# A change to a kernel

A Trainium2 kernel in Tile for eight cores. Each change is traced through the code before it is run; then its result is given, and at the end why.

## The inputs

From the reference program:

~~~python
D_MODEL = 1024
BATCH = 1
SEQ = 1024
DEPTH = 1
CHUNK = 64
D_MIX = D_MODEL
POOL_WIDTH = D_MIX // 2
POOL_WINDOWS = (2, 4, 8, 16)
POOL_GROUPS = len(POOL_WINDOWS)
POOL_CH = POOL_WIDTH // POOL_GROUPS
HEAD_DIM = 64
N_Q_HEADS = (D_MIX - POOL_WIDTH) // HEAD_DIM
N_KV_HEADS = 2
Q_PER_KV = N_Q_HEADS // N_KV_HEADS
WINDOW = 128
N_WIN_CHUNKS = WINDOW // CHUNK
D_FF = 4 * D_MODEL
Q_WIDTH = N_Q_HEADS * HEAD_DIM
KV_WIDTH = N_KV_HEADS * HEAD_DIM
IN_WIDTH = POOL_WIDTH + Q_WIDTH + 2 * KV_WIDTH
NORM_EPS = 1e-6
MASK_VALUE = -1e30
kernel_name = "hybrid_pool_swa_sink_alibi_trunk"
_drawn_inputs = setup_float32
def setup_float32(seed: int = 0) -> dict:
    key = jax.random.key(0)
    ks = jax.random.split(key, 12)
    f32 = jnp.float32
    x = jax.random.normal(ks[0], (BATCH, SEQ, D_MODEL), f32)
    norm1_g = 1.0 + 0.05 * jax.random.normal(ks[1], (DEPTH, D_MODEL), f32)
    w_in = jax.random.normal(ks[2], (DEPTH, D_MODEL, IN_WIDTH), f32) * D_MODEL ** -0.5
    pool_w = jax.random.normal(ks[3], (DEPTH, POOL_GROUPS, POOL_CH, POOL_CH), f32) * POOL_CH ** -0.5
    pool_scale = 1.0 + 0.1 * jax.random.normal(ks[4], (DEPTH, POOL_WIDTH), f32)
    q_norm_g = 1.0 + 0.05 * jax.random.normal(ks[5], (DEPTH, HEAD_DIM), f32)
    k_norm_g = 1.0 + 0.05 * jax.random.normal(ks[6], (DEPTH, HEAD_DIM), f32)
    sinks = 0.5 * jax.random.normal(ks[7], (DEPTH, N_Q_HEADS), f32)
    w_out = jax.random.normal(ks[8], (DEPTH, D_MIX, D_MODEL), f32) * D_MIX ** -0.5
    norm2_g = 1.0 + 0.05 * jax.random.normal(ks[9], (DEPTH, D_MODEL), f32)
    w_up = jax.random.normal(ks[10], (DEPTH, D_MODEL, D_FF), f32) * D_MODEL ** -0.5
    w_down = jax.random.normal(ks[11], (DEPTH, D_FF, D_MODEL), f32) * D_FF ** -0.5
    return {"x": x, "norm1_g": norm1_g, "w_in": w_in, "pool_w": pool_w,
            "pool_scale": pool_scale, "q_norm_g": q_norm_g, "k_norm_g": k_norm_g,
            "sinks": sinks, "w_out": w_out, "norm2_g": norm2_g,
            "w_up": w_up, "w_down": w_down}
def setup_float32(seed=0):
    import zlib
    import numpy as np
    out = dict(_drawn_inputs(seed))
    spreads = {}
    factors = {'q_norm_g': 7.525, 'k_norm_g': 7.373, 'sinks': 8.0}
    for name, (base, spread) in spreads.items():
        noise = np.random.default_rng([zlib.crc32(name.encode()), seed]).standard_normal(out[name].shape)
        drawn = base * np.exp(spread * noise) if base else spread * noise
        out[name] = __import__('jax').numpy.asarray(drawn.astype(out[name].dtype))
    for name, factor in factors.items():
        out[name] = (out[name] * factor).astype(out[name].dtype)
    return out
def setup_inputs():
    return {k: jnp.asarray(v).astype(jnp.bfloat16) for k, v in setup_float32(0).items()}
~~~

## The kernel

This version passes the check below.

~~~python
import itertools
import math
import ml_dtypes
import numpy as np
from concourse import bass, mybir
from concourse.libnrt import (
    PhysicalAddress,
    get_dma_mask_from_physical,
    logical_to_physical_core_id,
)
F32 = mybir.dt.float32
BF16 = mybir.dt.bfloat16
ACT = mybir.ActivationFunctionType
ALU = mybir.AluOpType
AX = mybir.AxisListType
POOL = mybir.EngineType.Pool
SP = mybir.EngineType.SP
PE = mybir.EngineType.PE
DVE = mybir.EngineType.DVE
ACTE = mybir.EngineType.Activation
P = 128
D = 1024
KD = D // P
NCORES = 8
ROWS = 128
FF = 1024
NPART = 3
NFB = FF // P
WINDOWS = (2, 4, 8, 16)
EPS = 1e-6
KEYS = 129
CHUNKS = ((0, 256), (256, 256), (512, 256), (768, 256))
NCH = len(CHUNKS)
def input_shard_spec():
    return {
        "w_up": (None, None, ("core_b", "hbm")),
        "w_down": (None, ("core_b", "hbm"), None),
    }
def _bias_table():
    i = np.arange(ROWS)
    j = np.arange(128)
    dist = np.abs((i % 64)[:, None] + 64 - j[None, :]).astype(np.float32)
    tab = np.zeros((NCORES, ROWS, 8, 128), np.float32)
    for h in range(8):
        tab[:, :, h, :] = -(2.0 ** (-(h + 1))) * dist
    tab[0, :64, :, :64] = -1e30
    tab = tab.reshape(NCORES, ROWS, 2, 2, 2, 128).transpose(0, 1, 3, 2, 4, 5)
    ext = np.zeros((NCORES, ROWS, 2, 2, 2, KEYS), np.float32)
    ext[..., :128] = tab
    return ext.reshape(NCORES, ROWS, 8 * KEYS).astype(ml_dtypes.bfloat16)
def _pool_tables():
    own = np.zeros((NCORES, 128, 4, 128), np.float32)
    halo = np.zeros((NCORES, 128, 4, 16), np.float32)
    for r in range(NCORES):
        for g, w in enumerate(WINDOWS):
            for t in range(128):
                tg = r * 128 + t
                cnt = min(tg + 1, w)
                for s in range(t - cnt + 1, t + 1):
                    if s >= 0:
                        own[r, s, g, t] += 1.0 / cnt
                    else:
                        halo[r, 32 * g + 32 + s, g, t] += 1.0 / cnt
                own[r, t, g, t] -= 1.0
    return (
        own.reshape(NCORES, 128, 512).astype(ml_dtypes.bfloat16),
        halo.reshape(NCORES, 128, 64).astype(ml_dtypes.bfloat16),
    )
def _route(arm, rank):
    first = arm.logical - arm.logical % 8
    phys = logical_to_physical_core_id(first + rank, arm.node_id_4, trn_type="TRN2")
    pa = PhysicalAddress.from_phys(phys)
    return pa, get_dma_mask_from_physical(arm.pa.phys, phys)
def kernel(tc, ins, outs):
    nc = tc.nc
    ident_d = nc.inline_tensor(np.eye(128, dtype=ml_dtypes.bfloat16), name="c_ident")
    bias_d = nc.inline_tensor(_bias_table(), name="c_bias")
    own_t, halo_t = _pool_tables()
    pown_d = nc.inline_tensor(own_t, name="c_pown")
    phalo_d = nc.inline_tensor(halo_t, name="c_phalo")
    with (
        tc.sbuf_pool(name="sb", bufs=1) as sb,
        tc.sbuf_pool(name="work", bufs=2) as wk,
        tc.psum_pool(name="ps", bufs=1) as pp,
    ):
        h2p = [sb.tile([P, 1 + j, KD * ROWS], BF16, name=f"h2p{j}") for j in range(2)]
        part_r = [
            [sb.tile([P, w], BF16, name=f"part_r{c}_{j}") for j in range(NPART)] for c, (_, w) in enumerate(CHUNKS)
        ]
        gat = [sb.tile([P, NCORES - 1, w], BF16, name=f"gat{c}") for c, (_, w) in enumerate(CHUNKS)]
        with tc.collective(
            replica_groups=[list(range(NCORES))],
            shared_outs=[h[:] for h in h2p] + [p[:] for pc in part_r for p in pc] + [g[:] for g in gat],
            sems=3 + 2 * NCH,
        ) as cc:
            with tc.manual_schedule(engines={PE, DVE, ACTE, SP, POOL}):
                _body(tc, nc, ins, outs, cc, sb, wk, pp, h2p, part_r, gat, ident_d, bias_d, pown_d, phalo_d)
def _body(tc, nc, ins, outs, cc, sb, wk, pp, h2p, part_r, gat, ident_d, bias_d, pown_d, phalo_d):
    out = outs[0]
    x = ins["x"]
    w_in, pool_w, w_out = ins["w_in"], ins["pool_w"], ins["w_out"]
    w_up, w_down = ins["w_up"], ins["w_down"]
    s_h2 = cc.sems[0:2]
    s_part = cc.sems[2 : 3 + NCH]
    s_g = cc.sems[3 + NCH :]
    def st(shape, dt, name):
        return sb.tile(shape, dt, name=name)
    def bank(b, name):
        return pp.tile([P, 512], F32, tag=f"b{b}", name=name)
    def bankh(b, name):
        return pp.tile([P, 1024], BF16, tag=f"b{b}", name=name)
    mm = nc.tensor.matmul
    tr = nc.tensor.transpose
    nc.scalar.preload_act_table_set("natural_log_exp_and_others")
    warm = st([P, 512], BF16, "warm")
    nc.vector.memset(warm[:], 0.0)
    wps = bank(0, "wps")
    def keep_warm(ps, n):
        for _ in range(n):
            mm(ps[:], warm[:, 0:128], warm[:], start=True, stop=True)
    keep_warm(wps, 9)
    w_in_v = w_in[0].rearrange("(p k) e -> p k e", k=KD)
    kchunks = ((0, 2), (2, 5), (5, 7), (7, 8))
    wqkv = [st([P, b - a, 768], BF16, f"wqkv{i}") for i, (a, b) in enumerate(kchunks)]
    def wq(k):
        for i, (a, b) in enumerate(kchunks):
            if a <= k < b:
                return wqkv[i][:, k - a, :]
    def load_wqkv(i):
        a, b = kchunks[i]
        nc.sync.dma_start(wqkv[i][:], w_in_v[:, a:b, 512:1280])
    ident = st([P, P], BF16, "ident")
    nc.scalar.dma_start(ident[:], ident_d[:, :])
    g1 = st([P, KD], BF16, "g1")
    nc.scalar.dma_start(g1[:], ins["norm1_g"][0].rearrange("(p k) -> p k", k=KD))
    gqb = st([P, 2, 64], BF16, "gqb")
    nc.gpsimd.dma_start(gqb[:, 0, :], ins["q_norm_g"][0].partition_broadcast(P))
    nc.gpsimd.dma_start(gqb[:, 1, :], ins["k_norm_g"][0].partition_broadcast(P))
    load_wqkv(0)
    pid = nc.sync.partition_id()
    xw1 = st([P, D], BF16, "xw1")
    xw0 = st([64, D], BF16, "xw0")
    nc.sync.dma_start(xw1[:], x[0, bass.ds(pid * 128, 128), :])
    nc.sync.dma_start(xw0[:], x[0, bass.ds((pid * 128 + 960) % 1024, 64), :])
    load_wqkv(1)
    load_wqkv(2)
    load_wqkv(3)
    sinkb = st([P, 8], BF16, "sinkb")
    nc.gpsimd.dma_start(sinkb[:], ins["sinks"][0].partition_broadcast(P))
    rowp = st([12, P], BF16, "rowp")
    nc.gpsimd.dma_start(rowp[0:4], ins["pool_scale"][0].rearrange("(g p) -> g p", p=P))
    nc.gpsimd.dma_start(rowp[4:12], ins["norm2_g"][0].rearrange("(g p) -> g p", p=P))
    wu = [st([P, 4, 512], BF16, f"wu{i}") for i in range(2)]
    for i in range(2):
        nc.sync.dma_start(wu[i][:], w_in_v[:, 4 * i : 4 * i + 4, 0:512])
    bias = st([P, 8 * KEYS], BF16, "bias")
    nc.sync.dma_start(bias[:], bias_d[bass.ds(pid, 1), :, :].rearrange("o p f -> (o p) f"))
    pown = st([P, 4, P], BF16, "pown")
    nc.sync.dma_start(pown[:].rearrange("p g t -> p (g t)"), pown_d[bass.ds(pid, 1), :, :].rearrange("o p f -> (o p) f"))
    phalo = st([P, 4, 16], BF16, "phalo")
    nc.sync.dma_start(phalo[:].rearrange("p g t -> p (g t)"), phalo_d[bass.ds(pid, 1), :, :].rearrange("o p f -> (o p) f"))
    poolw = st([P, 4, P], BF16, "poolw")
    nc.sync.dma_start(poolw[:], pool_w[0].rearrange("g c d -> c g d"))
    w_out_v = w_out[0].rearrange("(e p) d -> p e d", p=P)
    wo = [st([P, 4, D], BF16, f"wo{i}") for i in range(2)]
    for i in range(2):
        nc.sync.dma_start(wo[i][:], w_out_v[:, 4 * i : 4 * i + 4, :])
    w_up_v = w_up[0].rearrange("(k p) f -> p k f", p=P)
    wup = [st([P, KD, 256], BF16, f"wup{i}") for i in range(4)]
    for i in range(4):
        nc.sync.dma_start(wup[i][:], w_up_v[:, :, 256 * i : 256 * i + 256])
    g1f = st([P, KD], F32, "g1f")
    nc.vector.tensor_copy(g1f[:], g1[:])
    identf = st([64, 64], F32, "identf")
    nc.vector.tensor_copy(identf[:], ident[0:64, 0:64])
    identr = st([64, 4, 32], F32, "identr")
    nc.vector.tensor_copy(identr[:], ident[0:64, 32:64].unsqueeze(1).to_broadcast([64, 4, 32]))
    xT = st([P, KD, 192], BF16, "xT")
    xw1v = xw1[:].rearrange("s (p k) -> s k p", k=KD)
    xw0v = xw0[:].rearrange("s (p k) -> s k p", k=KD)
    tps = [bankh(1 + c, f"xtp{c}")[:, 0:384].rearrange("p (k s) -> p k s", s=192) for c in range(4)]
    def x_own(c):
        for kk in range(2):
            tr(tps[c][:, kk, 64:192], xw1v[:, 2 * c + kk, :], ident[:])
    def x_halo(c):
        for kk in range(2):
            tr(tps[c][:, kk, 0:64], xw0v[:, 2 * c + kk, :], ident[0:64, 0:64])
    def x_evac(c):
        nc.vector.tensor_tensor(
            xT[:, 2 * c : 2 * c + 2, :], tps[c], g1f[:, 2 * c : 2 * c + 2].unsqueeze(2).to_broadcast([P, 2, 192]), ALU.mult
        )
    ssx = st([P, 1], F32, "ssx")
    ssh = st([64, 1], F32, "ssh")
    sqs = wk.tile([P, D], F32, name="sqs", tag="sqs")
    nc.scalar.activation(sqs[:], xw1[:], ACT.Square, accum_out=ssx[:])
    x_own(0)
    x_own(1)
    x_halo(0)
    x_halo(1)
    for c in (2, 3):
        x_own(c)
        x_halo(c)
    for c in (0, 1, 3):
        x_evac(c)
    for k in (4, 5):
        nc.scalar.activation(xT[:, k, :], tps[2][:, k - 4, :], ACT.Copy, scale=g1f[:, k : k + 1])
    sqs2 = wk.tile([P, D], F32, name="sqs2", tag="sqs")
    nc.scalar.activation(sqs2[0:64], xw0[:], ACT.Square, accum_out=ssh[:])
    sx_ps = bank(0, "sx_ps")
    q_ps = bank(5, "q_ps")
    kv_ps = [bank(6 + W, f"kv_ps{W}") for W in range(2)]
    for k in range(KD):
        f = dict(start=k == 0, stop=k == KD - 1)
        for W in range(2):
            mm(kv_ps[W][:, 0:256], xT[:, k, 64 * W : 64 * W + 128], wq(k)[:, 512:768], **f)
        mm(q_ps[:], xT[:, k, 64:192], wq(k)[:, 0:512], **f)
        if k == 0:
            mm(sx_ps[64:128, 0:1], identf[:], ssx[0:64, :], start=True, stop=True)
        if k == 5:
            mm(sx_ps[:, 1:2], identr[:].rearrange("p a b -> p (a b)"), ssh[:], start=True, stop=True)
    varx = st([P, 3], F32, "varx")
    for dst, src in (
        (varx[:, 1:2], ssx[:]),
        (varx[0:64, 0:1], ssh[:]),
        (varx[64:128, 0:1], sx_ps[64:128, 0:1]),
        (varx[:, 2:3], sx_ps[:, 1:2]),
    ):
        nc.vector.tensor_scalar(dst, src, 1.0 / D, EPS, ALU.mult, ALU.add)
    eps8 = st([P, 8], F32, "eps8")
    nc.vector.tensor_scalar(
        eps8[:, 0:4].rearrange("p (w g) -> p w g", g=2), varx[:, 0:2].unsqueeze(2).to_broadcast([P, 2, 2]), EPS, None, ALU.mult
    )
    nc.vector.tensor_scalar(eps8[:, 4:8], varx[:, 1:2].to_broadcast([P, 4]), EPS, None, ALU.mult)
    rsx = st([P, 3], F32, "rsx")
    lnx = st([P, 3], F32, "lnx")
    nc.scalar.activation(lnx[:], varx[:], ACT.Ln)
    nc.scalar.activation(rsx[:], lnx[:], ACT.Exp, scale=-0.5)
    gqk = st([P, 64], F32, "gqk")
    nc.vector.scalar_tensor_tensor(gqk[:], gqb[:, 0, :], 1.0 / math.sqrt(64.0), gqb[:, 1, :], ALU.mult, ALU.mult)
    colp = st([P, 12], F32, "colp")
    s_ps = [[bank(0, "sA0"), bank(4, "sA1")], None]
    u1_ps = bank(1, "u1_ps")
    u0_ps = bank(2, "u0_ps")
    def bias_mm(a):
        for g in range(2):
            o = (4 * a + 2 * g) * KEYS
            mm(s_ps[a][g][:, 0 : 2 * KEYS], ident[:], bias[:, o : o + 2 * KEYS], start=True, stop=False)
    def u1_mm(k0, k1):
        for k in range(k0, k1):
            mm(u1_ps[:], xT[:, k, 64:192], wu[k // 4][:, k % 4, :], start=k == 0, stop=k == KD - 1)
    def u0_mm(k0, k1):
        for k in range(k0, k1):
            for g in range(4):
                mm(
                    u0_ps[32 * g : 32 * g + 32, 0:128],
                    xT[:, k, 32:64],
                    wu[k // 4][:, k % 4, 128 * g : 128 * g + 128],
                    start=k == 0,
                    stop=k == KD - 1,
                )
    sq8 = st([P, 8, 64], F32, "sq8")
    sqB = st([P, 4, 64], F32, "sqB")
    qsv = q_ps[:].rearrange("p (g a e) -> p a g e", g=2, a=2)
    qv = q_ps[:].rearrange("p (g a t d) -> p a g t d", g=2, a=2, t=2)
    for W in range(2):
        nc.scalar.activation(
            sq8[:, 2 * W : 2 * W + 2, :].rearrange("p g d -> p (g d)"), kv_ps[W][:, 0:128], ACT.Square
        )
    nc.scalar.activation(sq8[:, 4:8, :].rearrange("p (g t) d -> p g (t d)", g=2), qsv[:, 0], ACT.Square)
    nc.scalar.activation(sqB[:].rearrange("p (g t) d -> p g (t d)", g=2), qsv[:, 1], ACT.Square)
    kg = st([P, 4, 64], F32, "kg")
    for W in range(2):
        nc.vector.tensor_tensor(
            kg[:, 2 * W : 2 * W + 2],
            kv_ps[W][:, 0:128].rearrange("p (g d) -> p g d", d=64),
            gqk[:].unsqueeze(1).to_broadcast([P, 2, 64]),
            ALU.mult,
        )
    v = st([P, 2, 128], BF16, "v")
    for W in range(2):
        nc.scalar.activation(v[:, W, :], kv_ps[W][:, 128:256], ACT.Copy, scale=rsx[:, W : W + 1])
    ss8, r8 = st([P, 8], F32, "ss8"), st([P, 8], F32, "r8")
    ssB, rB = st([P, 4], F32, "ssB"), st([P, 4], F32, "rB")
    nc.vector.reduce_sum(ss8[:], sq8[:], axis=AX.X)
    nc.vector.scalar_tensor_tensor(ss8[:], ss8[:], 1.0 / 64, eps8[:], ALU.mult, ALU.add)
    nc.scalar.activation(ss8[:], ss8[:], ACT.Ln)
    nc.scalar.activation(r8[:], ss8[:], ACT.Exp, scale=-0.5)
    nc.vector.reduce_sum(ssB[:], sqB[:], axis=AX.X)
    nc.vector.scalar_tensor_tensor(ssB[:], ssB[:], 1.0 / 64, eps8[:, 4:8], ALU.mult, ALU.add)
    nc.scalar.activation(ssB[:], ssB[:], ACT.Ln)
    nc.scalar.activation(rB[:], ssB[:], ACT.Exp, scale=-0.5)
    kn = st([P, 4, 64], BF16, "kn")
    nc.gpsimd.tensor_tensor(kn[:], kg[:], r8[:, 0:4].unsqueeze(2).to_broadcast([P, 4, 64]), ALU.mult)
    qn = st([P, 4, 2, 64], BF16, "qn")
    for a in range(2):
        for g in range(2):
            rr = (r8[:, 4:8] if a == 0 else rB[:])[:, 2 * g : 2 * g + 2]
            nc.vector.tensor_tensor(
                qn[:, 2 * a : 2 * a + 2, g, :], qv[:, a, g], rr.unsqueeze(2).to_broadcast([P, 2, 64]), ALU.mult
            )
    tk = bankh(7, "tk")
    tq = [bankh(3, "tq0"), bankh(6, "tq1")]
    kT = st([P, 2, P], BF16, "kT")
    qT = [st([P, 2, P], BF16, f"qT{a}") for a in range(2)]
    def q_tr(a):
        for t in range(2):
            tr(tq[a][:, 128 * t : 128 * t + 128], qn[:, 2 * a + t].rearrange("p g d -> p (g d)"), ident[:])
    def s_mm(a):
        for t in range(2):
            for g in range(2):
                for n in range(2):
                    mm(
                        s_ps[a][g][64 * n : 64 * n + 64, KEYS * t : KEYS * t + 128],
                        qT[a][64 * g : 64 * g + 64, t, 64 * n : 64 * n + 64],
                        kT[64 * g : 64 * g + 64, n, :],
                        start=False,
                        stop=t == 1,
                    )
    u1 = st([P, 512], BF16, "u1")
    u0 = st([P, 128], BF16, "u0")
    u1_mm(0, 4)
    u0_mm(0, 4)
    u1_mm(4, 8)
    nc.vector.tensor_copy(
        bias[:].rearrange("p (a g t j) -> p a g t j", a=2, g=2, j=KEYS)[:, :, :, :, 128],
        sinkb[:].rearrange("p (g a t) -> p a g t", g=2, a=2),
    )
    q_tr(0)
    nc.scalar.copy(qT[0][:].rearrange("p t i -> p (t i)"), tq[0][:, 0:256])
    for W in range(2):
        tr(tk[:, 128 * W : 128 * W + 128], kn[:, 2 * W : 2 * W + 2].rearrange("p g d -> p (g d)"), ident[:])
    nc.vector.tensor_copy(kT[:].rearrange("p w j -> p (w j)"), tk[:, 0:256])
    u0_mm(4, 8)
    q_tr(1)
    nc.vector.tensor_copy(qT[1][:].rearrange("p t i -> p (t i)"), tq[1][:, 0:256])
    bias_mm(0)
    s_mm(0)
    nc.scalar.activation(u1[:], u1_ps[:], ACT.Copy, scale=rsx[:, 1:2])
    nc.scalar.activation(u0[:], u0_ps[:, 0:128], ACT.Copy, scale=rsx[:, 2:3])
    pl_ps = bank(3, "pl_ps")
    for g in range(4):
        gs = slice(128 * g, 128 * g + 128)
        mm(pl_ps[:, gs], u1[:, gs], pown[:, g, :], start=True, stop=False)
        mm(pl_ps[:, 128 * g : 128 * g + 16], u0[:], phalo[:, g, :], start=False, stop=True)
    s_ps[1] = [bank(5, "sB0"), bank(7, "sB1")]
    bias_mm(1)
    s_mm(1)
    def stat(name):
        return st([P, 2, 2, 2], F32, name)
    nm, den, rec = stat("nm"), stat("den"), stat("rec")
    pe = st([P, 8, KEYS + 1], BF16, "pe")
    pT = st([P, 8, P], BF16, "pT")
    abT = st([P, 8, P], BF16, "abT")
    pld = st([P, 4, P], BF16, "pld")
    def sm_max(a, g):
        nc.vector.reduce_max(
            nm[:, a, g],
            s_ps[a][g][:, 0 : 2 * KEYS].rearrange("p (t j) -> p t j", j=KEYS),
            axis=AX.X,
            negate=True,
        )
    def sm_exp(a, g):
        for t in range(2):
            nc.scalar.activation(
                pe[:, 4 * a + 2 * g + t, 0:KEYS],
                s_ps[a][g][:, KEYS * t : KEYS * t + KEYS],
                ACT.Exp,
                bias=nm[:, a, g, t : t + 1],
                accum_out=den[:, a, g, t : t + 1],
            )
    sm_max(0, 0)
    sm_max(0, 1)
    sm_exp(0, 0)
    sm_exp(0, 1)
    nc.vector.tensor_copy(pld[:].rearrange("p g t -> p (g t)"), pl_ps[:])
    colps = bankh(6, "colps")
    tr(colps[:, 0:12], rowp[:, :], ident[0:12, 0:12])
    for g in range(2):
        sm_max(1, g)
        sm_exp(1, g)
    nc.vector.tensor_copy(colp[:], colps[:, 0:12])
    pt_ps = bankh(6, "pt_ps")
    x1_cols = ((0, 512), (512, 256), (768, 256))
    x1_ps = [bank(1, "x1_ps0"), bank(2, "x1_ps1")]
    o_ps = bank(4, "o_ps")
    on = st([P, 2, 4, 64], BF16, "on")
    ot_ps = bankh(3, "ot_ps")
    def p_tr(a):
        for i in range(4 * a, 4 * a + 4):
            tr(pt_ps[:, 128 * i : 128 * i + 128], pe[:, i, 0:128], ident[:])
    def pv(a):
        for g in range(2):
            for t in range(2):
                for n in range(2):
                    o = 256 * a + 128 * g + 64 * t
                    mm(
                        o_ps[64 * n : 64 * n + 64, o : o + 64],
                        pT[:, 4 * a + 2 * g + t, 64 * n : 64 * n + 64],
                        v[:, n, 64 * g : 64 * g + 64],
                        start=True,
                        stop=True,
                    )
    def o_norm(a):
        nc.vector.tensor_tensor(
            on[:, a],
            o_ps[:, 256 * a : 256 * a + 256].rearrange("p (h d) -> p h d", d=64),
            rec[:, a].rearrange("p g t -> p (g t)").unsqueeze(2).to_broadcast([P, 4, 64]),
            ALU.mult,
        )
    def o_tr(a):
        for g in range(2):
            o = 256 * a + 128 * g
            tr(ot_ps[:, o : o + 128], on[:, a, 2 * g : 2 * g + 2].rearrange("p t d -> p (t d)"), ident[:])
    def ab_b(a):
        return abT[:, 4:8, :].rearrange("p (g a) i -> p a g i", a=2)[:, a]
    def ot_v(a):
        return ot_ps[:, 256 * a : 256 * a + 256].rearrange("p (g i) -> p g i", g=2)
    def wo_mm(c, blocks):
        c0, cw = x1_cols[c]
        for e in blocks:
            mm(x1_ps[c][:, 0:cw], abT[:, e, :], wo[e // 4][:, e % 4, c0 : c0 + cw], start=False, stop=e == 7)
    def residual(c):
        c0, cw = x1_cols[c]
        mm(x1_ps[c][:, 0:cw], ident[:], xw1[:, c0 : c0 + cw], start=True, stop=False)
    residual(0)
    residual(1)
    mix_ps = bank(0, "mix_ps")
    for g in range(4):
        mm(mix_ps[:, 128 * g : 128 * g + 128], poolw[:, g, :], pld[:, g, :], start=True, stop=True)
    p_tr(0)
    nc.vector.tensor_tensor(
        abT[:, 0:4, :],
        mix_ps[:].rearrange("p (g t) -> p g t", t=128),
        colp[:, 0:4].unsqueeze(2).to_broadcast([P, 4, P]),
        ALU.mult,
    )
    nc.vector.tensor_copy(pT[:, 0:4, :].rearrange("p h i -> p (h i)"), pt_ps[:, 0:512])
    wo_mm(0, (0,))
    pv(0)
    nc.vector.reciprocal(rec[:, 0], den[:, 0])
    o_norm(0)
    wo_mm(0, (1,))
    p_tr(1)
    nc.scalar.copy(pT[:, 4:8, :].rearrange("p h i -> p (h i)"), pt_ps[:, 512:1024])
    nc.vector.reciprocal(rec[:, 1], den[:, 1])
    o_tr(0)
    nc.vector.tensor_copy(ab_b(0), ot_v(0))
    wo_mm(0, (2,))
    pv(1)
    o_norm(1)
    wo_mm(0, (3,))
    x1_ps.append(bank(7, "x1_ps2"))
    residual(2)
    wo_mm(1, (0, 1))
    o_tr(1)
    nc.scalar.copy(ab_b(1), ot_v(1))
    wo_mm(1, (2, 3))
    wo_mm(2, (0, 1, 2, 3))
    wo_mm(0, (4, 6, 5, 7))
    wo_mm(1, (4, 6, 5, 7))
    x1b = st([P, D], BF16, "x1b")
    h2o = st([P, KD * ROWS], BF16, "h2o")
    h2ov = h2o[:].rearrange("p (k t) -> p k t", t=ROWS)
    def h2_tr(hf):
        t2 = bankh((5, 6, 0, 3)[hf], f"t2_{hf}")
        t2v = t2[:, 0:256].rearrange("p (k s) -> p k s", s=128)
        for kk in range(2):
            k = hf * 2 + kk
            tr(t2v[:, kk, :], x1b[:, 128 * k : 128 * k + 128], ident[:])
        return t2v
    def h2_dve(hf, t2v):
        nc.vector.tensor_tensor(
            h2ov[:, 2 * hf : 2 * hf + 2, :],
            t2v,
            colp[:, 4 + 2 * hf : 6 + 2 * hf].unsqueeze(2).to_broadcast([P, 2, 128]),
            ALU.mult,
        )
    def h2_act(hf, t2v):
        for kk in range(2):
            k = 2 * hf + kk
            nc.scalar.activation(h2ov[:, k, :], t2v[:, kk, :], ACT.Copy, scale=colp[:, 4 + k : 5 + k])
    nc.vector.tensor_copy(x1b[:, 0:512], x1_ps[0][:])
    ta = h2_tr(0)
    tb = h2_tr(1)
    wo_mm(2, (4, 6, 5, 7))
    nc.scalar.copy(x1b[:, 512:768], x1_ps[1][:, 0:256])
    h2_dve(0, ta)
    h2_act(1, tb)
    ta = h2_tr(2)
    nc.scalar.copy(x1b[:, 768:1024], x1_ps[2][:, 0:256])
    h2_dve(2, ta)
    tb = h2_tr(3)
    h2_dve(3, tb)
    for arm in tc.SwitchCoreId([POOL], n=256):
        r = arm.logical % 8
        for j in range(NPART):
            pa, mask = _route(arm, r ^ (j + 1))
            dst = h2p[0][:, 0, :] if j == 0 else h2p[1][:, j - 1, :]
            cc.remote_dma(
                dst, h2o[:], remote_sem=s_h2[min(j, 1)], pid=pa.pnc, routing_id=pa.rid, dma_engine_mask=mask
            )
    cc.wait_inc(s_h2[0], 16, acquire=[h2p[0][:]])
    cc.wait_inc(s_h2[1], 32, acquire=[h2p[1][:]])
    x1 = st([P, D], F32, "x1")
    ss2 = st([P, 3], F32, "ss2")
    r2 = st([P, 1], F32, "r2")
    def row_stats():
        for c, (c0, cw) in enumerate(x1_cols):
            sq3 = wk.tile([P, 512], F32, name="sq3", tag="sq3")
            nc.scalar.activation(sq3[:, 0:cw], x1_ps[c][:, 0:cw], ACT.Square, accum_out=ss2[:, c : c + 1])
            nc.vector.tensor_copy(x1[:, c0 : c0 + cw], x1_ps[c][:, 0:cw])
        ms2 = st([P, 1], F32, "ms2")
        nc.vector.reduce_sum(ms2[:], ss2[:], axis=AX.X)
        nc.vector.tensor_scalar(ms2[:], ms2[:], 1.0 / D, EPS, ALU.mult, ALU.add)
        nc.vector.reciprocal(r2[:], ms2[:])
    def relu2(dst, ps, n):
        rl = wk.tile([P, 512], BF16, name="rl", tag="rl")
        nc.scalar.activation(rl[:, 0:n], ps, ACT.Relu)
        nc.vector.scalar_tensor_tensor(dst, ps, 0.0, rl[:, 0:n], ALU.max, ALU.mult)
    hido = st([P, NFB, ROWS], BF16, "hido")
    hidp = st([P, NFB, NPART * ROWS], BF16, "hidp")
    h2v = h2o[:].rearrange("p (k t) -> p k t", t=ROWS)
    hp0 = h2p[0][:].rearrange("p j (k t) -> p k (j t)", t=ROWS)
    hp1 = h2p[1][:].rearrange("p j (k t) -> p k j t", t=ROWS)
    def up_mm(ps, f, k, rhs):
        mm(ps, wup[f // 2][:, k, 128 * (f % 2) : 128 * (f % 2) + 128], rhs, start=k == 0, stop=k == KD - 1)
    for fg in range(4):
        hp = bank((4, 6, 5, 0)[fg], f"hp_{fg}")
        for fi in range(2):
            for k in range(KD):
                up_mm(hp[:, 128 * fi : 128 * fi + 128], 2 * fg + fi, k, h2v[:, k, :])
        relu2(hido[:, 2 * fg : 2 * fg + 2, :].rearrange("p f t -> p (f t)"), hp[:, 0:256], 256)
        if fg == 0:
            row_stats()
    w_dn_v = w_down[0].rearrange("(f p) d -> p f d", p=P)
    wdn = [st([P, 4, D], BF16, f"wdn{i}") for i in range(2)]
    for fg in range(4):
        hp = bank((3, 4, 6, 5)[fg], f"hq_{fg}")
        for fi in range(2):
            for k in range(KD):
                up_mm(hp[:, 128 * fi : 128 * fi + 128], 2 * fg + fi, k, hp0[:, k])
        rl = wk.tile([P, 512], BF16, name="rl", tag="rl")
        nc.scalar.activation(rl[:, 0:256], hp[:, 0:256], ACT.Relu)
        nc.vector.scalar_tensor_tensor(
            hidp[:, 2 * fg : 2 * fg + 2, 0:128],
            hp[:, 0:256].rearrange("p (f t) -> p f t", f=2),
            0.0,
            rl[:, 0:256].rearrange("p (f t) -> p f t", f=2),
            ALU.max,
            ALU.mult,
        )
    for i in range(2):
        nc.scalar.copy(wdn[i][0:1, 0, 0:2], hidp[0:1, 0, 0:2])
        nc.sync.dma_start(wdn[i][:], w_dn_v[:, 4 * i : 4 * i + 4, :])
    for fg in range(4):
        hp = bank((0, 7, 1, 2)[fg], f"hr_{fg}")
        for fi in range(2):
            for k in range(KD):
                up_mm(hp[:, 256 * fi : 256 * fi + 256].rearrange("p (j t) -> p j t", j=2), 2 * fg + fi, k, hp1[:, k])
        rl = wk.tile([P, 512], BF16, name="rl", tag="rl")
        nc.scalar.activation(rl[:], hp[:], ACT.Relu)
        nc.vector.scalar_tensor_tensor(
            hidp[:, 2 * fg : 2 * fg + 2, 128:384],
            hp[:].rearrange("p (f t) -> p f t", f=2),
            0.0,
            rl[:].rearrange("p (f t) -> p f t", f=2),
            ALU.max,
            ALU.mult,
        )
    banks = itertools.cycle((0, 7, 3, 4, 5, 6, 1, 2))
    def down(ps, lhs, c0, cw, last=True):
        for f in range(NFB):
            mm(
                ps[:, 0:cw],
                lhs(f),
                wdn[f // 4][:, f % 4, c0 : c0 + cw],
                start=f == 0,
                stop=last and f == NFB - 1,
            )
    def partner(c, j):
        c0, cw = CHUNKS[c]
        yp = bank(next(banks), f"yp{c}_{j}")
        down(yp, lambda f: hidp[:, f, 128 * j : 128 * j + 128], c0, cw)
        part_s = st([P, cw], BF16, f"part_s{c}_{j}")
        if j == 1:
            nc.vector.tensor_copy(part_s[:], yp[:, 0:cw])
        else:
            nc.scalar.copy(part_s[:], yp[:, 0:cw])
        return c, j, part_s
    part_sem = [(s_part[c],) * NPART for c in range(NCH - 1)] + [(s_part[NCH - 1],) * 2 + (s_part[NCH],)]
    def send_parts(*which):
        for arm in tc.SwitchCoreId([POOL], n=256):
            r = arm.logical % 8
            for c, j, part_s in which:
                pa, mask = _route(arm, r ^ (j + 1))
                cc.remote_dma(
                    part_r[c][j][:],
                    part_s[:],
                    remote_sem=part_sem[c][j],
                    pid=pa.pnc,
                    routing_id=pa.rid,
                    dma_engine_mask=mask,
                )
    def parts_arrive(c):
        if c < NCH - 1:
            cc.wait_inc(s_part[c], 48, acquire=[part_r[c][j][:] for j in range(NPART)])
        else:
            cc.wait_inc(s_part[c], 32, acquire=[part_r[c][j][:] for j in range(2)])
            cc.wait_inc(s_part[NCH], 16, acquire=[part_r[c][2][:]])
    base = st([P, D], F32, "base")
    def add_part(c, j):
        c0, cw = CHUNKS[c]
        cs = slice(c0, c0 + cw)
        prev = x1 if j == 0 else base
        nc.vector.scalar_tensor_tensor(base[:, cs], part_r[c][j][:], r2[:, 0:1], prev[:, cs], ALU.mult, ALU.add)
    def own_mm(c):
        c0, cw = CHUNKS[c]
        yo = bank(next(banks), f"yo{c}")
        down(yo, lambda f: hido[:, f, :], c0, cw, last=False)
        return yo
    def own_close(c, yo):
        c0, cw = CHUNKS[c]
        cs = slice(c0, c0 + cw)
        mm(yo[:, 0:cw], ident[:], part_r[c][NPART - 1][:], start=False, stop=True)
        fin = st([P, cw], BF16, f"fin{c}")
        nc.vector.scalar_tensor_tensor(fin[:], yo[:, 0:cw], r2[:, 0:1], base[:, cs], ALU.mult, ALU.add)
        return fin
    def gather(c, fin):
        c0, cw = CHUNKS[c]
        cs = slice(c0, c0 + cw)
        nc.scalar.dma_start(out[0, 0:ROWS, cs], fin[:])
        for arm in tc.SwitchCoreId([POOL, SP], n=256):
            r = arm.logical % 8
            if r == 0:
                total = sum(bin(_route(arm, q)[1]).count("1") for q in range(1, NCORES))
                cc.wait_inc(s_g[c], total, acquire=[gat[c][:]])
                nc.sync.dma_start(out[0, ROWS:, cs].rearrange("(r p) d -> p r d", p=P), gat[c][:])
            else:
                pa, mask = _route(arm, 0)
                cc.remote_dma(
                    gat[c][:, r - 1, :], fin[:], remote_sem=s_g[c], pid=pa.pnc, routing_id=pa.rid, dma_engine_mask=mask
                )
    def add_parts(c):
        add_part(c, 0)
        add_part(c, 1)
    send_parts(partner(0, 0), partner(0, 1), partner(0, 2))
    parts_arrive(0)
    send_parts(partner(1, 0))
    add_parts(0)
    gather(0, own_close(0, own_mm(0)))
    send_parts(partner(1, 1), partner(1, 2), partner(2, 0))
    parts_arrive(1)
    add_parts(1)
    gather(1, own_close(1, own_mm(1)))
    send_parts(*[partner(c, j) for c, j in ((2, 1), (2, 2), (3, 0), (3, 1), (3, 2))])
    parts_arrive(2)
    parts_arrive(3)
    add_parts(2)
    add_parts(3)
    gather(2, own_close(2, own_mm(2)))
    gather(3, own_close(3, own_mm(3)))
~~~

## The check

Each version is built for the chip and then run in the instruction-level simulator with its race detector on. The run must end, and the outputs must be finite and agree with the reference within bounds. A version can fail by a data race, a semaphore race, a deadlock, NaN or inf, wrong values, a read of memory that it has not written, or a refusal by the build. The simulator fills memory that was never written with NaN and refuses most reads of bytes that still belong to an earlier tile. Tile gives a tile its slot at its first write; tiles of one tag take their slots in the order in which the code first writes them, while other ready work may be reordered; a deadlock over slots is found when the kernel is built.

## Change 1, to the kernel above

~~~diff
--- before.py
+++ after.py
@@ -87,7 +87,7 @@
         part_r = [
             [sb.tile([P, w], BF16, name=f"part_r{c}_{j}") for j in range(NPART)] for c, (_, w) in enumerate(CHUNKS)
         ]
-        gat = [sb.tile([P, NCORES - 1, w], BF16, name=f"gat{c}") for c, (_, w) in enumerate(CHUNKS)]
+        gat = [sb.tile([P, NCORES, w], BF16, name=f"gat{c}") for c, (_, w) in enumerate(CHUNKS)]
         with tc.collective(
             replica_groups=[list(range(NCORES))],
             shared_outs=[h[:] for h in h2p] + [p[:] for pc in part_r for p in pc] + [g[:] for g in gat],
@@ -330,11 +330,11 @@
     for W in range(2):
         tr(tk[:, 128 * W : 128 * W + 128], kn[:, 2 * W : 2 * W + 2].rearrange("p g d -> p (g d)"), ident[:])
     nc.vector.tensor_copy(kT[:].rearrange("p w j -> p (w j)"), tk[:, 0:256])
+    bias_mm(0)
+    s_mm(0)
     u0_mm(4, 8)
     q_tr(1)
     nc.vector.tensor_copy(qT[1][:].rearrange("p t i -> p (t i)"), tq[1][:, 0:256])
-    bias_mm(0)
-    s_mm(0)
     nc.scalar.activation(u1[:], u1_ps[:], ACT.Copy, scale=rsx[:, 1:2])
     nc.scalar.activation(u0[:], u0_ps[:, 0:128], ACT.Copy, scale=rsx[:, 2:3])
     pl_ps = bank(3, "pl_ps")
@@ -373,15 +373,15 @@
     sm_exp(0, 0)
     sm_exp(0, 1)
     nc.vector.tensor_copy(pld[:].rearrange("p g t -> p (g t)"), pl_ps[:])
-    colps = bankh(6, "colps")
+    colps = bankh(2, "colps")
     tr(colps[:, 0:12], rowp[:, :], ident[0:12, 0:12])
     for g in range(2):
         sm_max(1, g)
         sm_exp(1, g)
     nc.vector.tensor_copy(colp[:], colps[:, 0:12])
     pt_ps = bankh(6, "pt_ps")
-    x1_cols = ((0, 512), (512, 256), (768, 256))
-    x1_ps = [bank(1, "x1_ps0"), bank(2, "x1_ps1")]
+    x1_cols = ((0, 256), (256, 256), (512, 256), (768, 256))
+    x1_ps = [bank(1, "x1_ps0")]
     o_ps = bank(4, "o_ps")
     on = st([P, 2, 4, 64], BF16, "on")
     ot_ps = bankh(3, "ot_ps")
@@ -423,7 +423,6 @@
         c0, cw = x1_cols[c]
         mm(x1_ps[c][:, 0:cw], ident[:], xw1[:, c0 : c0 + cw], start=True, stop=False)
     residual(0)
-    residual(1)
     mix_ps = bank(0, "mix_ps")
     for g in range(4):
         mm(mix_ps[:, 128 * g : 128 * g + 128], poolw[:, g, :], pld[:, g, :], start=True, stop=True)
@@ -435,34 +434,38 @@
         ALU.mult,
     )
     nc.vector.tensor_copy(pT[:, 0:4, :].rearrange("p h i -> p (h i)"), pt_ps[:, 0:512])
-    wo_mm(0, (0,))
+    x1_ps.append(bank(2, "x1_ps1"))
+    residual(1)
+    wo_mm(0, (0, 1))
+    p_tr(1)
+    nc.scalar.copy(pT[:, 4:8, :].rearrange("p h i -> p (h i)"), pt_ps[:, 512:1024])
     pv(0)
     nc.vector.reciprocal(rec[:, 0], den[:, 0])
     o_norm(0)
-    wo_mm(0, (1,))
-    p_tr(1)
-    nc.scalar.copy(pT[:, 4:8, :].rearrange("p h i -> p (h i)"), pt_ps[:, 512:1024])
+    x1_ps.append(bank(7, "x1_ps2"))
+    residual(2)
+    wo_mm(0, (2, 3))
     nc.vector.reciprocal(rec[:, 1], den[:, 1])
     o_tr(0)
     nc.vector.tensor_copy(ab_b(0), ot_v(0))
-    wo_mm(0, (2,))
+    wo_mm(1, (0, 1, 2))
     pv(1)
     o_norm(1)
-    wo_mm(0, (3,))
-    x1_ps.append(bank(7, "x1_ps2"))
-    residual(2)
-    wo_mm(1, (0, 1))
+    wo_mm(1, (3,))
+    x1_ps.append(bank(6, "x1_ps3"))
+    residual(3)
+    wo_mm(2, (0, 1))
     o_tr(1)
     nc.scalar.copy(ab_b(1), ot_v(1))
-    wo_mm(1, (2, 3))
-    wo_mm(2, (0, 1, 2, 3))
-    wo_mm(0, (4, 6, 5, 7))
-    wo_mm(1, (4, 6, 5, 7))
+    wo_mm(2, (2, 3))
+    wo_mm(3, (0, 1, 2, 3))
+    for c in range(4):
+        wo_mm(c, (4, 6, 5, 7))
     x1b = st([P, D], BF16, "x1b")
     h2o = st([P, KD * ROWS], BF16, "h2o")
     h2ov = h2o[:].rearrange("p (k t) -> p k t", t=ROWS)
     def h2_tr(hf):
-        t2 = bankh((5, 6, 0, 3)[hf], f"t2_{hf}")
+        t2 = bankh((5, 0, 4, 3)[hf], f"t2_{hf}")
         t2v = t2[:, 0:256].rearrange("p (k s) -> p k s", s=128)
         for kk in range(2):
             k = hf * 2 + kk
@@ -479,18 +482,18 @@
         for kk in range(2):
             k = 2 * hf + kk
             nc.scalar.activation(h2ov[:, k, :], t2v[:, kk, :], ACT.Copy, scale=colp[:, 4 + k : 5 + k])
-    nc.vector.tensor_copy(x1b[:, 0:512], x1_ps[0][:])
-    ta = h2_tr(0)
-    tb = h2_tr(1)
-    wo_mm(2, (4, 6, 5, 7))
-    nc.scalar.copy(x1b[:, 512:768], x1_ps[1][:, 0:256])
-    h2_dve(0, ta)
-    h2_act(1, tb)
-    ta = h2_tr(2)
-    nc.scalar.copy(x1b[:, 768:1024], x1_ps[2][:, 0:256])
-    h2_dve(2, ta)
-    tb = h2_tr(3)
-    h2_dve(3, tb)
+    nc.vector.tensor_copy(x1b[:, 0:256], x1_ps[0][:, 0:256])
+    nc.scalar.copy(x1b[:, 256:512], x1_ps[1][:, 0:256])
+    t0 = h2_tr(0)
+    t1 = h2_tr(1)
+    nc.vector.tensor_copy(x1b[:, 512:768], x1_ps[2][:, 0:256])
+    h2_act(1, t1)
+    t2 = h2_tr(2)
+    nc.scalar.copy(x1b[:, 768:1024], x1_ps[3][:, 0:256])
+    h2_dve(0, t0)
+    t3 = h2_tr(3)
+    h2_dve(2, t2)
+    h2_dve(3, t3)
     for arm in tc.SwitchCoreId([POOL], n=256):
         r = arm.logical % 8
         for j in range(NPART):
@@ -502,7 +505,7 @@
     cc.wait_inc(s_h2[0], 16, acquire=[h2p[0][:]])
     cc.wait_inc(s_h2[1], 32, acquire=[h2p[1][:]])
     x1 = st([P, D], F32, "x1")
-    ss2 = st([P, 3], F32, "ss2")
+    ss2 = st([P, 4], F32, "ss2")
     r2 = st([P, 1], F32, "r2")
     def row_stats():
         for c, (c0, cw) in enumerate(x1_cols):
@@ -525,7 +528,7 @@
     def up_mm(ps, f, k, rhs):
         mm(ps, wup[f // 2][:, k, 128 * (f % 2) : 128 * (f % 2) + 128], rhs, start=k == 0, stop=k == KD - 1)
     for fg in range(4):
-        hp = bank((4, 6, 5, 0)[fg], f"hp_{fg}")
+        hp = bank((0, 5, 4, 3)[fg], f"hp_{fg}")
         for fi in range(2):
             for k in range(KD):
                 up_mm(hp[:, 128 * fi : 128 * fi + 128], 2 * fg + fi, k, h2v[:, k, :])
@@ -535,7 +538,7 @@
     w_dn_v = w_down[0].rearrange("(f p) d -> p f d", p=P)
     wdn = [st([P, 4, D], BF16, f"wdn{i}") for i in range(2)]
     for fg in range(4):
-        hp = bank((3, 4, 6, 5)[fg], f"hq_{fg}")
+        hp = bank((1, 2, 7, 6)[fg], f"hq_{fg}")
         for fi in range(2):
             for k in range(KD):
                 up_mm(hp[:, 128 * fi : 128 * fi + 128], 2 * fg + fi, k, hp0[:, k])
@@ -553,7 +556,7 @@
         nc.scalar.copy(wdn[i][0:1, 0, 0:2], hidp[0:1, 0, 0:2])
         nc.sync.dma_start(wdn[i][:], w_dn_v[:, 4 * i : 4 * i + 4, :])
     for fg in range(4):
-        hp = bank((0, 7, 1, 2)[fg], f"hr_{fg}")
+        hp = bank((0, 5, 4, 3)[fg], f"hr_{fg}")
         for fi in range(2):
             for k in range(KD):
                 up_mm(hp[:, 256 * fi : 256 * fi + 256].rearrange("p (j t) -> p j t", j=2), 2 * fg + fi, k, hp1[:, k])
@@ -567,7 +570,7 @@
             ALU.max,
             ALU.mult,
         )
-    banks = itertools.cycle((0, 7, 3, 4, 5, 6, 1, 2))
+    banks = itertools.cycle((1, 2, 7, 6, 4, 5, 0, 3))
     def down(ps, lhs, c0, cw, last=True):
         for f in range(NFB):
             mm(
@@ -588,19 +591,21 @@
             nc.scalar.copy(part_s[:], yp[:, 0:cw])
         return c, j, part_s
     part_sem = [(s_part[c],) * NPART for c in range(NCH - 1)] + [(s_part[NCH - 1],) * 2 + (s_part[NCH],)]
-    def send_parts(*which):
-        for arm in tc.SwitchCoreId([POOL], n=256):
-            r = arm.logical % 8
-            for c, j, part_s in which:
-                pa, mask = _route(arm, r ^ (j + 1))
-                cc.remote_dma(
-                    part_r[c][j][:],
-                    part_s[:],
-                    remote_sem=part_sem[c][j],
-                    pid=pa.pnc,
-                    routing_id=pa.rid,
-                    dma_engine_mask=mask,
-                )
+    def send_part(arm, c, j, part_s):
+        pa, mask = _route(arm, (arm.logical % 8) ^ (j + 1))
+        cc.remote_dma(
+            part_r[c][j][:], part_s[:], remote_sem=part_sem[c][j], pid=pa.pnc, routing_id=pa.rid, dma_engine_mask=mask
+        )
+    def send_fin(arm, c, fin):
+        r = arm.logical % 8
+        pa, mask = _route(arm, 0)
+        cc.remote_dma(gat[c][:, r, :], fin[:], remote_sem=s_g[c], pid=pa.pnc, routing_id=pa.rid, dma_engine_mask=mask)
+    def store(arm, c):
+        if arm.logical % 8 == 0:
+            c0, cw = CHUNKS[c]
+            total = sum(bin(_route(arm, q)[1]).count("1") for q in range(NCORES))
+            cc.wait_inc(s_g[c], total, acquire=[gat[c][:]])
+            nc.sync.dma_start(out[0].rearrange("(r p) d -> p r d", p=P)[:, :, c0 : c0 + cw], gat[c][:])
     def parts_arrive(c):
         if c < NCH - 1:
             cc.wait_inc(s_part[c], 48, acquire=[part_r[c][j][:] for j in range(NPART)])
@@ -625,37 +630,42 @@
         fin = st([P, cw], BF16, f"fin{c}")
         nc.vector.scalar_tensor_tensor(fin[:], yo[:, 0:cw], r2[:, 0:1], base[:, cs], ALU.mult, ALU.add)
         return fin
-    def gather(c, fin):
-        c0, cw = CHUNKS[c]
-        cs = slice(c0, c0 + cw)
-        nc.scalar.dma_start(out[0, 0:ROWS, cs], fin[:])
-        for arm in tc.SwitchCoreId([POOL, SP], n=256):
-            r = arm.logical % 8
-            if r == 0:
-                total = sum(bin(_route(arm, q)[1]).count("1") for q in range(1, NCORES))
-                cc.wait_inc(s_g[c], total, acquire=[gat[c][:]])
-                nc.sync.dma_start(out[0, ROWS:, cs].rearrange("(r p) d -> p r d", p=P), gat[c][:])
-            else:
-                pa, mask = _route(arm, 0)
-                cc.remote_dma(
-                    gat[c][:, r - 1, :], fin[:], remote_sem=s_g[c], pid=pa.pnc, routing_id=pa.rid, dma_engine_mask=mask
-                )
     def add_parts(c):
         add_part(c, 0)
         add_part(c, 1)
-    send_parts(partner(0, 0), partner(0, 1), partner(0, 2))
+    ps = [partner(0, j) for j in range(NPART)]
+    for arm in tc.SwitchCoreId([POOL], n=256):
+        for p in ps:
+            send_part(arm, *p)
     parts_arrive(0)
-    send_parts(partner(1, 0))
+    p10 = partner(1, 0)
     add_parts(0)
-    gather(0, own_close(0, own_mm(0)))
-    send_parts(partner(1, 1), partner(1, 2), partner(2, 0))
+    fin0 = own_close(0, own_mm(0))
+    ps = [partner(1, 1), partner(1, 2), partner(2, 0)]
+    for arm in tc.SwitchCoreId([POOL, SP], n=256):
+        send_part(arm, *p10)
+        send_fin(arm, 0, fin0)
+        store(arm, 0)
+        for p in ps:
+            send_part(arm, *p)
     parts_arrive(1)
     add_parts(1)
-    gather(1, own_close(1, own_mm(1)))
-    send_parts(*[partner(c, j) for c, j in ((2, 1), (2, 2), (3, 0), (3, 1), (3, 2))])
+    fin1 = own_close(1, own_mm(1))
+    ps = [partner(c, j) for c, j in ((2, 1), (2, 2), (3, 0), (3, 1), (3, 2))]
+    for arm in tc.SwitchCoreId([POOL, SP], n=256):
+        send_fin(arm, 1, fin1)
+        store(arm, 1)
+        for p in ps:
+            send_part(arm, *p)
     parts_arrive(2)
     parts_arrive(3)
     add_parts(2)
-    add_parts(3)
-    gather(2, own_close(2, own_mm(2)))
-    gather(3, own_close(3, own_mm(3)))
+    add_part(3, 0)
+    fin2 = own_close(2, own_mm(2))
+    add_part(3, 1)
+    fin3 = own_close(3, own_mm(3))
+    for arm in tc.SwitchCoreId([POOL, SP], n=256):
+        send_fin(arm, 2, fin2)
+        send_fin(arm, 3, fin3)
+        store(arm, 2)
+        store(arm, 3)
~~~

### Trace

1. Hunks in order.
 - `gat` grows from 7 to 8 row blocks: 4 chunks × 512 bytes, 2 KiB per partition.
 - `bias_mm(0)`/`s_mm(0)` (banks 0, 4) move ahead of `u0_mm(4, 8)` (bank 2) and `q_tr(1)` (bank 6).
 - `colps` moves from bank 6 to bank 2.
 - `x1_cols` becomes four 256-wide pieces in banks 1, 2, 7, 6, and `residual`/`wo_mm` are reordered around `p_tr`, `pv`, `o_tr`.
 - `h2_tr` uses banks 5, 0, 4, 3, and the x1b copies are split in four.
 - `ss2` has four columns.
 - `hp_` uses 0,5,4,3; `hq_` uses 1,2,7,6; `hr_` uses 0,5,4,3; the cycle is 1,2,7,6,4,5,0,3.
 - `send_parts` and `gather` become `send_part`, `send_fin`, `store`. Core 0 now sends to itself, the ACT store goes, and sends and waits share switches.
 - In the tail, `add_part(3, 1)` moves after `own_close(2)`.

2. Early scores. Could `bias_mm(0)` now read `bias` before the sink column is in it? The DVE copy into column 128 is still written earlier, so the dependency remains. Bank 0's previous tile is `sx_ps`, last read by the DVE varx loop; bank 4's is `tps[3]`, last read by `x_evac(3)`. Both precede. `s_mm(0)` needs `qT[0]` (ACT) and `kT` (DVE), each fed by transposes earlier on PE. DVE's next item, `qT[1]`, waits for `q_tr(1)`, later on PE, and nothing ahead of `q_tr(1)` needs it. There is no cycle.

3. The split u0 accumulation. `u0_mm(0, 4)` sets bank 2's bits and `s_mm(0)` now sits between the halves. Does a start clear bank 2? `bias_mm(0)` starts in banks 0 and 4. The Trainium skill's PSUM page limits a first matmul's clearing to the bank it writes and its quadrants, so the u0 partial sums survive. The four u0 groups each own a quadrant.

4. Bank 2 chain: `u0_ps`, `colps`, `x1_ps1`, `hq_1`. The `colps` transpose waits for ACT's `u0` read, which precedes the `sm_exp` calls on ACT and needs only `u0_mm(4, 8)`. `residual(1)` waits for DVE's `colp` copy, which follows `sm_max(1, 1)`, fed by `s_mm(1)`, already past on PE. `residual(1)` is now after `p_tr(0)` and the mix, and the order is satisfiable.

5. Bank 6 chain: `kv_ps0`, `tq1`, `pt_ps`, `x1_ps3`, `hq_3`. `residual(3)` waits for the ACT copy of `pt_ps[:, 512:1024]`, fed by `p_tr(1)` earlier on PE. Bank 7: `kv_ps1`, `tk`, `sB1`, `x1_ps2`, `hq_2`. `residual(2)` waits for `sm_exp(1, 1)`, earlier on ACT than that pT copy.

6. Does PE ever stand before work it waits on? Sequence: `p_tr(0)`, `residual(1)`, `wo_mm(0, (0, 1))` (needs DVE's abT multiply), `p_tr(1)` (needs DVE's pT copy to leave the bank and the four `sm_exp(1, …)` pieces), `pv(0)`, `residual(2)`, `wo_mm(0, (2, 3))`, `o_tr(0)` (needs `o_norm(0)`), `wo_mm(1, (0, 1, 2))`, `pv(1)`, `wo_mm(1, (3,))`, `residual(3)`, `wo_mm(2, (0, 1))`, `o_tr(1)`. DVE: abT, pT, rec, `o_norm(0)`, rec, `ab_b(0)`, `o_norm(1)`. Each needs only PE work before it. The writes of `pv(1)` into `o_ps` and `o_tr(1)` into `ot_ps` share a bank with earlier DVE reads; Tile orders same-bank pairs within one tile.

7. Blocks per piece. Piece 0: (0,1), (2,3), (4,6,5,7). Piece 1: (0,1,2), (3), tail. Piece 2: (0,1), (2,3), tail. Piece 3: (0..3), tail. Each gets all eight once, after its own residual with `start=True`, and `stop` falls on e=7, the last. `ab_b(0)` fills blocks 4 and 6, `ab_b(1)` 5 and 7, all before the tail. Each piece owns a bank, so no start hits another piece. `x1_ps` has length 1, 2, 3, 4 when indices 0..3 are first used.

8. h2. `h2_tr(0)` reads x1b columns 0..255 (DVE copy), `h2_tr(1)` 256..511 (ACT), `h2_tr(2)` 512..767 (DVE), `h2_tr(3)` 768..1023 (ACT). Their banks were last held by sB0 (read by `sm_exp(1, 0)`), mix_ps (abT multiply), o_ps (`o_norm(1)`), ot_ps (`ab_b(1)`), all done earlier. ACT's order is x1b piece 1, `h2_act(1)`, x1b piece 3; `h2_act(1)` needs only `h2_tr(1)`. h2o k pairs 0,1 / 2,3 / 4,5 / 6,7 are each written once. The outer name `t2` does not disturb the local `t2` in `h2_tr`.

9. Later banks. `hp_0..3` follow t2_1, t2_0, t2_2, t2_3, consumed by h2 evacuation. `hq_0..3` follow x1_ps0..3, which `row_stats` reads at fg == 0, earlier in the code; four pieces match `ss2`'s four columns, and x1 columns 0..1023 are all written. `hr_` follows `hp_` in the same banks. The cycle gives yp0 in 1,2,7, yp1_0 in 6, yo0 in 4, then 5,0,3, yo1 in 1, then 2,7,6,4,5, yo2 in 0, yo3 in 3. Each reuse follows a copy earlier in the code.

10. Gather. Shapes: `gat[c][:, r, :]` is [128, 256], r = 0..7; the store is `[:, :, c0 : c0 + cw]` of a [128, 8, 1024] view against [128, 8, 256]. All eight blocks are written, block 0 by core 0's own send, so the ACT store's removal leaves no row missing. `total` sums q = 0..7, including core 0's own mask. Is a self-route legal? `get_dma_mask_from_physical(phys, phys)` is not printed and the Trainium skill does not say; the count is taken from the same mask, so send and wait agree.

11. Can core 0's wait starve others, if it holds POOL? In the second switch it sends (1,0) and fin0, then waits for all fin0. A peer's fin0 needs `parts_arrive(0)` only, and core 0 sent parts 0 in the first switch. In the third it waits for all fin1, which need parts 1: (1,0), (1,1), (1,2) went out in the second switch. In the last, fin2 and fin3 need parts 2 and 3, sent in the second and third. No circle forms. The own fin is sent before each wait.

12. Semaphore counts. s_part[0..2] get three sends of 16 against 48; s_part[3] two against 32; s_part[4] one against 16. Each s_g has one wait per core-0 run and distinct increments per chunk. 2 + 5 + 4 = 11 semaphores match `3 + 2 * NCH`. Nothing shares a wait.

13. Tail. `own_close(2)` reads base 512..767, complete after `add_parts(2)`; base 768..1023 gets both parts before `own_close(3)`. `fin2` and `fin3` exist before the last switch.

14. Weighing: orders, banks, counts and shapes all close. The riskiest access is core 0's write into its own `gat[c][:, 0, :]`, closed by `cc.wait_inc(s_g[c], total, acquire=[gat[c][:]])` with `total` over all eight ranks; the unseen self-route remains the doubt. The forecast is a pass.

Verdict before the run: it passes the check (chance of passing: 80 in 100).

### Result

The version passed the check.

## Why change 1 passed

A near version deadlocked:

~~~text
concourse.bass_interp.DeadlockException: Deadlock detected!
Tile t2_1_514 (needed by I-515, InstMatmult from kernel.py::472) is waiting for a slot of tag 'b6' of pool 'ps' (bufs=1); all of that tag's slots are held by x1_ps3_478.
If the tiles on a line above must be live at the same time, raise bufs= for their tag or give some of them another tag.
Core 0, ins I-516, InstMatmult from kernel.py::472 deadlocked waiting for instruction I-515, InstMatmult from kernel.py::472 to start in instruction I-516
Core 0, ins I-518, InstActivation from kernel.py::484 deadlocked waiting for instruction I-516, InstMatmult from kernel.py::472 to complete in instruction I-518
[cut]
~~~

From that version to this one:

~~~diff
--- before.py
+++ after.py
@@ -466,5 +466,5 @@
     h2ov = h2o[:].rearrange("p (k t) -> p k t", t=ROWS)
     def h2_tr(hf):
-        t2 = bankh((5, 6, 0, 3)[hf], f"t2_{hf}")
+        t2 = bankh((5, 0, 4, 3)[hf], f"t2_{hf}")
         t2v = t2[:, 0:256].rearrange("p (k s) -> p k s", s=128)
         for kk in range(2):
@@ -529,5 +529,5 @@
         mm(ps, wup[f // 2][:, k, 128 * (f % 2) : 128 * (f % 2) + 128], rhs, start=k == 0, stop=k == KD - 1)
     for fg in range(4):
-        hp = bank((4, 5, 0, 3)[fg], f"hp_{fg}")
+        hp = bank((0, 5, 4, 3)[fg], f"hp_{fg}")
         for fi in range(2):
             for k in range(KD):
@@ -557,5 +557,5 @@
         nc.sync.dma_start(wdn[i][:], w_dn_v[:, 4 * i : 4 * i + 4, :])
     for fg in range(4):
-        hp = bank((4, 5, 0, 3)[fg], f"hr_{fg}")
+        hp = bank((0, 5, 4, 3)[fg], f"hr_{fg}")
         for fi in range(2):
             for k in range(KD):
~~~

The fragile place is the lifetime of the four `x1_ps` tiles. They hold banks 1, 2, 7 and 6 from their residual matmul until `row_stats()`, which reads them for the squares and the fp32 `x1`. That call stands after the first up block, `hp_0`, which reads `h2o`, which all four `h2_tr` tiles feed. So no tile first written after a bank's residual matmul and needed before `row_stats()` may take that bank.

The line that keeps this is `t2 = bankh((5, 0, 4, 3)[hf], f"t2_{hf}")`. Those banks last held sB0, `mix_ps`, `o_ps` and `ot_ps`, all read earlier. `hp_0` sits in bank 0, freed by `h2_act(1, t1)`.

The near version gave `t2_1` bank 6, and the message says so: I-515 waits for 'b6', held by x1_ps3. I-516 waits behind I-515. I-518, an activation at `h2_act`'s line, waits for I-516. The rest of the circle is cut; from the code it runs through `h2o`, `hp_0` and `row_stats()`. The rule, from the message and from bufs=1, is that a tag's next tile waits until the slot's holder has had its last use. The order changes of `hp_` and `hr_` do not bear on this; whether the old orders would pass with the new `h2_tr` banks is not run.

On a chip. No chip run of this version is shown, and a pass in the simulator leaves that open.

The trace in hindsight. The forecast was right. Steps 8 and 9 decide it: they name the earlier holders of banks 5, 0, 4, 3 and put `row_stats` before `hq_`.

False words, none changing the outcome:
- Step 4, "needs only `u0_mm(4, 8)`": that ACT copy also reads `rsx`.
- Step 6, "Each needs only PE work": the reciprocals read `den`, which ACT's `sm_exp` writes.
- Step 8, "needs only `h2_tr(1)`": `h2_act` also reads `colp`.
- Step 9, "Each reuse follows a copy": `yp3_1` takes bank 4 after `yo0`, which is read by `own_close`'s `scalar_tensor_tensor`, not by a copy; that read is still earlier in the code.
- Step 11, "needs `parts_arrive(0)` only": fin0 also needs `own_mm(0)`, `base` and `r2`. "then waits for all fin0" and "In the third it waits for all fin1": `wait_inc` executes nothing here; the `gat` store is held.
- Step 12, "Nothing shares a wait": the three sends of a chunk share one wait of 48, as the step itself counts; what holds is that no two `wait_inc` calls name the same semaphore.

Step 10 left the unprinted self-route open; the pass settles it for the simulator. Step 14 ranked that above the `x1_ps` lifetimes.

To carry over. When a change spreads a long-lived result over more single-slot PSUM tags, list for each tag every tile first written after the result's own tile there and before that result's last reader, and check that neither any of them nor, under `tc.manual_schedule`, anything written after its first write on the same engine is needed by that reader's predecessors.
